# A change to a kernel

A Trainium2 kernel in raw Bass. Each change is traced through the code before it is run; then its result is given, and at the end why.

## The inputs

From the reference program:

~~~python
D_MODEL = 1024
BATCH = 1
SEQ = 256
DEPTH = 2
N_MIXERS = 2
N_ATTN_LAYERS = (DEPTH + 1) // 2
N_GDN_LAYERS = DEPTH // 2
D_FF = 2816
NORM_EPS = 1e-6
ATTN_Q_HEADS = 16
ATTN_KV_HEADS = 4
ATTN_HEAD_DIM = 64
ATTN_GROUP = ATTN_Q_HEADS // ATTN_KV_HEADS
WINDOW = 128
ATTN_BLOCK = 128
ROPE_DIM = ATTN_HEAD_DIM // 4
ROPE_THETA = 500000.0
ATTN_Q_W = ATTN_Q_HEADS * ATTN_HEAD_DIM
ATTN_KV_W = ATTN_KV_HEADS * ATTN_HEAD_DIM
ATTN_IN = ATTN_Q_W + 2 * ATTN_KV_W
GDN_HEADS = 8
GDN_DK = 128
GDN_DV = 128
GDN_CONV = 4
GDN_CHUNK = 64
GDN_QK_W = GDN_HEADS * GDN_DK
GDN_V_W = GDN_HEADS * GDN_DV
GDN_CONV_W = 2 * GDN_QK_W + GDN_V_W
GDN_IN = GDN_CONV_W + GDN_V_W + 2 * GDN_HEADS
kernel_name = "hybrid_swa_sink_gdn_macaron"
_drawn_inputs = setup_inputs
def setup_inputs(seed: int = 0) -> dict:
    key = jax.random.key(seed)
    ks = jax.random.split(key, 24)
    f32 = jnp.float32
    def nrm(k, shape, fan_in):
        return jax.random.normal(k, shape, f32) * (fan_in ** -0.5)
    def gain(k, shape):
        return 1.0 + 0.05 * jax.random.normal(k, shape, f32)
    x = jax.random.normal(ks[0], (BATCH, SEQ, D_MODEL), f32)
    positions = (jnp.arange(SEQ, dtype=jnp.int32)[None, :]
                 + jax.random.randint(ks[1], (BATCH, 1), 0, 4096, dtype=jnp.int32))
    dt = jnp.exp(jax.random.uniform(ks[17], (N_GDN_LAYERS, GDN_HEADS), f32, np.log(1e-3), np.log(1e-1)))
    return {
        "x": x,
        "positions": positions,
        "ffn1_norm": gain(ks[2], (DEPTH, D_MODEL)),
        "ffn1_w_gate_up": nrm(ks[3], (DEPTH, D_MODEL, 2 * D_FF), D_MODEL),
        "ffn1_w_down": nrm(ks[4], (DEPTH, D_FF, D_MODEL), D_FF),
        "mix_norm": gain(ks[5], (DEPTH, D_MODEL)),
        "ffn2_norm": gain(ks[6], (DEPTH, D_MODEL)),
        "ffn2_w_gate_up": nrm(ks[7], (DEPTH, D_MODEL, 2 * D_FF), D_MODEL),
        "ffn2_w_down": nrm(ks[8], (DEPTH, D_FF, D_MODEL), D_FF),
        "attn_w_in": nrm(ks[9], (N_ATTN_LAYERS, D_MODEL, ATTN_IN), D_MODEL),
        "attn_b_in": 0.02 * jax.random.normal(ks[10], (N_ATTN_LAYERS, ATTN_IN), f32),
        "attn_sinks": jax.random.normal(ks[11], (N_ATTN_LAYERS, ATTN_Q_HEADS), f32),
        "attn_w_out": nrm(ks[12], (N_ATTN_LAYERS, ATTN_Q_W, D_MODEL), ATTN_Q_W),
        "attn_b_out": 0.02 * jax.random.normal(ks[13], (N_ATTN_LAYERS, D_MODEL), f32),
        "gdn_w_in": nrm(ks[14], (N_GDN_LAYERS, D_MODEL, GDN_IN), D_MODEL),
        "gdn_conv_w": nrm(ks[15], (N_GDN_LAYERS, GDN_CONV, GDN_CONV_W), GDN_CONV),
        "gdn_A_log": jnp.log(jax.random.uniform(ks[16], (N_GDN_LAYERS, GDN_HEADS), f32, 1.0, 16.0)),
        "gdn_dt_bias": dt + jnp.log(-jnp.expm1(-dt)),
        "gdn_norm_w": gain(ks[18], (N_GDN_LAYERS, GDN_DV)),
        "gdn_w_out": nrm(ks[19], (N_GDN_LAYERS, GDN_V_W, D_MODEL), GDN_V_W),
        "final_norm": gain(ks[20], (D_MODEL,)),
    }
def setup_inputs(seed=0):
    import zlib
    import numpy as np
    out = dict(_drawn_inputs(seed))
    spreads = {}
    factors = {'gdn_norm_w': 2.681}
    for name, (base, spread) in spreads.items():
        noise = np.random.default_rng([zlib.crc32(name.encode()), seed]).standard_normal(out[name].shape)
        drawn = base * np.exp(spread * noise) if base else spread * noise
        out[name] = __import__('jax').numpy.asarray(drawn.astype(out[name].dtype))
    for name, factor in factors.items():
        out[name] = (out[name] * factor).astype(out[name].dtype)
    return out
~~~

## The kernel

This version passes the check below. Parts that the changes do not touch are left out, as marked.

~~~python
from contextlib import ExitStack
import numpy as np
import concourse.bass as bass
from concourse import mybir
ALU = mybir.AluOpType
ACT = mybir.ActivationFunctionType
F32 = mybir.dt.float32
F32R = mybir.dt.float32r
BF16 = mybir.dt.bfloat16
I32 = mybir.dt.int32
AX = mybir.AxisListType.X
P = 128
D = 1024
SEQ = 256
TT = SEQ // P
# ... lines 16 to 28 left out
MASKED = -1e30
GH, DK = 8, 128
HG = 4
NG = GH // HG
# ... lines 33 to 38 left out
GDN_IN_UNITS = 4 * NG * 2
# ... lines 40 to 50 left out
GDN_COLS = [part * D + g * HG * DK for g in range(NG) for part in range(4)]
# ... lines 52 to 75 left out
Q_FILL = FIRST_FILLS + sum(items[-1] + 2 <= Q_STEP for items in FILLS)
FILL_NO = [FIRST_FILLS + n + (2 if items[-1] + 2 > Q_STEP else 0) for n, items in enumerate(FILLS)]
OUTS = [(c, t) for c in range(2) for t in range(TT)]
OUT_LAST = [max(i for i, (t1, p) in enumerate(ITEMS) if t1 == t and p // HALF_PAIRS == c) for c, t in OUTS]
OUT_PV = [ITEM_FILL[i] + 1 for i in OUT_LAST]
OFF_STEP = OUT_LAST
SINK_STEP = [i + 1 for i in OUT_LAST]
INV_STEP = [i + 2 for i in OUT_LAST]
ROW_STEP = [i + 4 for i in OUT_LAST]
TURN_STEP = [i + 5 for i in OUT_LAST]
HI_STEP = [i + 6 for i in OUT_LAST]
LO_STEP = [i + 7 for i in OUT_LAST]
BIAS_STEP = 14
PIECE_STEP = {6: 0, 7: 4, 8: 8, 9: 12}
OUT_PARTS = {11: [(0, 1, 0, 0)], 12: [(0, 1, 0, 1)], 13: [(0, 1, 1, 0)], 14: [(0, 1, 1, 1)],
# ... lines 91 to 101 stand in the diff
TURN = [6.28125, 0.001935302734375, TWO_PI - 6.28125 - 0.001935302734375]
ROUND = 12582912.0
PI_BELOW = 3.1415925
INV_FREQ = THETA ** (-np.arange(0, 2 * ROT, 2, dtype=np.float32) / (2 * ROT))
def build(nc, x, positions, ffn1_norm, ffn1_w_gate_up, ffn1_w_down, mix_norm, ffn2_norm,
# ... lines 107 to 112 stand in the diff
        def sem(name):
            return ctx.enter_context(nc.semaphore(name))
        sb("to_grid_0", [P, 96])
        x_sb = sb("x_sb", [P, TT, D])
        xT_hi = sb("xT_hi", [P, KT, SEQ], F32R)
        xT_lo = sb("xT_lo", [P, KT, SEQ], F32R)
        w_raw = [sb(f"w_raw{i}", [P, UNIT]) for i in range(RING)]
        w_hi = [sb(f"w_hi{i}", [P, UNIT], F32R) for i in range(RING)]
        w_lo = [sb(f"w_lo{i}", [P, UNIT], F32R) for i in range(RING)]
        y_sb = sb("y_sb", [P, TT, D])
        ident = sb("ident", [P, P])
        diag_rstd = sb("diag_rstd", [P, TT, P])
        norm_cols = sb("norm_cols", [P, NORM_ROWS])
        conv_cols = sb("conv_cols", [P, CONV_ROWS])
        ssq = sb("ssq", [P, TT])
# ... lines 128 to 160 left out
            sm_sum = sb("sm_sum", [P, TT * PAIRS, 2], F32, att_mem)
            sm_total = sb("sm_total", [P, TT * PAIRS, 2], F32, att_mem)
            sm_inv = sb("sm_inv", [P, TT * PAIRS, 2], F32, att_mem)
            pos_i = sb("pos_i", [P, TT], I32, att_mem)
            pos_f = sb("pos_f", [P, TT], F32, att_mem)
            invf = sb("invf", [P, 8, ROT], F32, att_mem)
            ang = sb("ang", [P, 2, TT, 8 * ROT], F32, att_mem)
            turns = sb("turns", [P, 2, TT, 8 * ROT], F32, att_mem)
            sincos = sb("sincos", [P, 2, TT, 8, ROT], F32, att_mem)
            rot = [sb(f"rot{i}", [P, 8, ROT], F32, att_mem) for i in range(4)]
        with ExitStack() as gdn_mem:
            g_oT_hi = sb("g_oT_hi", [P, KT, SEQ], F32R, gdn_mem)
            g_oT_lo = sb("g_oT_lo", [P, KT, SEQ], F32R, gdn_mem)
            cT = [sb(f"{n}_T", [P, HG, SEQ], F32, gdn_mem) for n in "qkv"]
# ... lines 175 to 182 stand in the diff
            level = {b: sb(f"level{b}", [P, P], F32, gdn_mem) for b in LEVELS}
            AqkT = [sb(f"AqkT{t}", [P, HG, P], F32, gdn_mem) for t in range(TT)]
            norm_w = sb("norm_w", [P, DK], F32, gdn_mem)
            gates = sb("gates", [P, 10, TT, GH], F32, gdn_mem)
            sc = sb("sc", [P, 14, TT, HG], F32, gdn_mem)
            head_vec = sb("head_vec", [P, 3, GH], F32, gdn_mem)
            sb("to_grid_2", [P, 88], F32, gdn_mem)
            with ExitStack() as early:
                wba_hi = sb("wba_hi", [P, KT, P], F32R, early)
                wba_lo = sb("wba_lo", [P, KT, P], F32R, early)
                ba_T = sb("ba_T", [P, SEQ], F32, early)
                wba = sb("wba", [P, KT, 2 * GH], F32, early)
            with ExitStack() as late:
                Lm = [sb(f"Lm{t}", [P, HG, P], F32, late) for t in range(TT)]
# ... lines 197 to 201 left out
            X_of = [[X[t], Lm[t]] for t in range(TT)]
        bank = [ctx.enter_context(nc.psum_tensor(f"bank{i}", [P, BANK], F32)) for i in range(8)]
# ... lines 204 to 273 left out
        gate_dve = sem("gate_dve")
        gate_act = sem("gate_act")
        dec_psum = sem("dec_psum")
        conv_first = sem("conv_first")
        conv_sum = sem("conv_sum")
        conv_ready = sem("conv_ready")
        z_silu = sem("z_silu")
        z_ready = sem("z_ready")
        g_fill = sem("g_fill")
        g_evac_act = sem("g_evac_act")
        g_evac_k = sem("g_evac_k")
        k_scales = sem("k_scales")
        kq_inv = sem("kq_inv")
        kq_root = sem("kq_root")
        o_inv = sem("o_inv")
# ... lines 289 to 295 stand in the diff
        QK_psum = sem("QK_psum")
        A_ready = sem("A_ready")
        Aqk_ready = sem("Aqk_ready")
        X_ready = sem("X_ready")
        XT_psum = sem("XT_psum")
        XT_copied = sem("XT_copied")
        X_kept = sem("X_kept")
        A_packed = sem("A_packed")
        Y_psum = sem("Y_psum")
        Y_ready = sem("Y_ready")
        Z_psum = sem("Z_psum")
        U_psum = sem("U_psum")
        U_ready = sem("U_ready")
        W_psum = sem("W_psum")
        W_ready = sem("W_ready")
# ... lines 311 to 353 left out
        def _(sp):
            def load(u0, i, src):
                if u0 >= RING or looped(i):
                    wait_split(sp, u0 - RING, i)
                for half in range(2):
                    dst, s = src(half)
                    sp.dma_start(dst(w_raw[u0 % RING]), s).then_inc(raw_loaded[u0 % RING], 16)
            def gate_up(u0, i, w, kh, c):
                v = w.rearrange("(h t p) (g c n) -> h g c p t n", h=2, t=4, p=P, g=2, c=NCH)
                load(u0, i, lambda g: (
                    lambda raw: raw[:].rearrange("p (t g n) -> p t g n", t=4, g=2)[:, :, g, :], v[kh, g, c]))
            def first_part(u0, j):
                v = ffn1_w_gate_up[0].rearrange("(h t p) (g c n) -> h t c p g n", h=2, t=4, p=P, g=2, c=NCH)
                sp.dma_start(w_raw[u0][:, j * BANK:(j + 1) * BANK].rearrange("p (g n) -> p g n", g=2),
# ... lines 368 to 371 left out
            def columns(u0, w, kh, col):
                v = w.rearrange("(h s t p) n -> h s p t n", h=2, s=2, t=2, p=P)
                load(u0, 0, lambda s: (
                    lambda raw: raw[:, s * D:(s + 1) * D].rearrange("p (t n) -> p t n", t=2),
                    v[kh, s][:, :, col:col + BANK]))
            def ffn(f, w_gu, w_down):
                u = U_FFN[f]
                if f:
                    for kh in range(2):
                        gate_up(u + kh, 0, w_gu, kh, 0)
                def two_chunks(i):
                    for c in range(2):
                        for kh in range(2):
                            if u + 2 + 2 * c + kh >= FIRST or looped(i):
                                gate_up(u + 2 + 2 * c + kh, i, w_gu, kh, 2 * i + 1 + c)
                rounds(sp, f, two_chunks)
                for d in range(DOWN_UNITS):
                    rows(u + GU_UNITS + d, w_down, d)
# ... lines 390 to 395 stand in the diff
            load_x(1, 0)
            first_part(0, 2)
            first_part(0, 3)
            load_x(0, 1)
            first_part(1, 0)
            first_part(1, 1)
            load_x(1, 1)
            first_part(1, 2)
            first_part(1, 3)
            for j in range(4):
                first_part(2, j)
            ffn(0, ffn1_w_gate_up[0], ffn1_w_down[0])
            for n, col in enumerate(ATT_COLS):
                for kh in range(2):
                    columns(U_ATT + 2 * n + kh, attn_w_in[0], kh, col)
            for d in range(OUT_UNITS):
                rows(U_ATT_OUT + d, attn_w_out[0], d)
            ffn(1, ffn2_w_gate_up[0], ffn2_w_down[0])
# ... lines 414 to 419 stand in the diff
            ffn(3, ffn2_w_gate_up[1], ffn2_w_down[1])
            for t in range(TT):
                for half in range(2):
                    at = slice(half * BANK, (half + 1) * BANK)
                    if (t, half) != (1, 0):
                        sp.wait_ge(y_ready[t][half], 1)
                        sp.dma_start(out[0, t * P:(t + 1) * P, at], y_sb[:, t, at]).then_inc(out_stored, 16)
            sp.wait_ge(out_stored, 16 * 2 * TT)
        @block.gpsimd
        def _(pool):
            steps = [0]
            def after(ins):
                steps[0] += 1
                ins.then_inc(pool_step, 1)
                pool.wait_ge(pool_step, steps[0])
            after(pool.memset(ident[:], 0.0))
            pool.affine_select(ident[:], ident[:], pattern=[[-1, P]], compare_op=ALU.not_equal, fill=1.0,
                               base=0, channel_multiplier=1).then_inc(ident_ready, 1)
# ... lines 438 to 441 left out
            pool.tensor_copy(ident_bf[:], ident[:])
            after(pool.memset(score_mask[:], 0.0))
            pool.affine_select(score_mask[:, 0, :], score_mask[:, 0, :], pattern=[[1, P]],
                               compare_op=ALU.is_gt, fill=MASKED, base=0, channel_multiplier=-1)
            pool.affine_select(score_mask[:, 1, :], score_mask[:, 1, :], pattern=[[-1, P]],
                               compare_op=ALU.is_ge, fill=MASKED, base=0,
                               channel_multiplier=1).then_inc(a_mask, 1)
            def rotate(v, t, heads):
                r1, r2 = v[:, :, 0:ROT], v[:, :, ROT:2 * ROT]
                sin, cos = sincos[:, 0, t, 0:heads, :], sincos[:, 1, t, 0:heads, :]
                m = [r[:, 0:heads, :] for r in rot]
                pool.tensor_tensor(m[0], r1, cos, ALU.mult)
                pool.tensor_tensor(m[1], r2, sin, ALU.mult)
                pool.tensor_tensor(m[2], r2, cos, ALU.mult)
                after(pool.tensor_tensor(m[3], r1, sin, ALU.mult))
                pool.tensor_tensor(r1, m[0], m[1], ALU.subtract)
                return pool.tensor_tensor(r2, m[2], m[3], ALU.add)
            pool.wait_ge(rope_ready, 1)
            for t in range(TT):
                pool.wait_ge(q_biased, TT + t + 1)
                rotate(y_sb[:, t, BANK:D].rearrange("p (h d) -> p h d", d=DH), t, BANK // DH).then_inc(q_rot, 1)
                pool.wait_ge(q_rot, TT + t + 1)
            pool.wait_ge(unit_done, U_GDN)
# ... lines 465 to 475 stand in the diff
            for b in LEVELS:
                pool.memset(level[b][:], 1.0)
            after(pool.memset(block_columns(level1[:], 1, 0), -1.0))
            views = [(1, block_columns(level1[:], 1, 0)[:, :, 0], lambda sign: [[2 * sign, P // 2]])]
            for b in LEVELS:
                views.append((0, level[b][:].rearrange("p (n b) -> p n b", b=b),
                              lambda sign, b=b: [[b * sign, P // b], [0, b]]))
            for first, v, pattern in views:
                z = pool.affine_select(v, v, pattern=pattern(-1), compare_op=ALU.is_ge,
                                       fill=0.0, base=-first, channel_multiplier=1)
            after(z)
            for (first, v, pattern), last in zip(views, [1] + [b - 1 for b in LEVELS]):
                z = pool.affine_select(v, v, pattern=pattern(1), compare_op=ALU.is_ge,
                                       fill=0.0, base=last, channel_multiplier=-1)
            z.then_inc(g_masks, 1)
            pool.wait_ge(g_loaded, 16 * G_LOADS)
            nl = len(LEVELS)
            for g in range(NG):
                if g:
                    pool.wait_ge(O_psum, TT * g)
                else:
                    pool.wait_ge(ba_psum, 1)
# ... lines 498 to 503 stand in the diff
                        pool.tensor_copy(A_odd[t][n][:].rearrange("p (n b) -> p n b", b=b),
                                         block_columns(AT[t].rearrange("p h n -> p (h n)"), b, 1)).then_inc(A_packed, 1)
                for n, b in enumerate(LEVELS):
                    x, y = n % 2, (n + 1) % 2
                    for t in range(TT):
                        pool.wait_ge(X_ready, TT * ((nl + 1) * g + n) + t + 1)
                        if n == 0:
                            pool.wait_ge(X_odd, TT * g + t + 1)
                            pool.wait_ge(g_fill, FILLS_G * g + FILL_AQK + t + 1)
                        else:
                            pool.wait_ge(X_kept, TT * (nl * g + n - 1) + t + 1)
                        pool.tensor_copy(next_halves(X_of[t][y], b, 1),
                                         by_next(half_of(X_of[t][x], 1), b)).then_inc(X_kept, 1)
                for t in range(TT):
                    pool.wait_ge(z_silu, TT * g + t + 1)
                    pool.tensor_tensor(y_sb[:, t, 0:HG * DK].rearrange("p (h n) -> p h n", h=HG), y_sb[:, t, 0:HG * DK].rearrange("p (h n) -> p h n", h=HG),
                                       norm_w[:].unsqueeze(1).broadcast_to([P, HG, DK]),
# ... lines 521 to 526 left out
        def _(act):
            def split_hi(u0, i=0):
# ... lines 529 to 531 left out
                act.activation(w_hi[u0 % RING][:], w_raw[u0 % RING][:], ACT.Copy).then_inc(hi_ready, 1)
            def parts_hi(u0):
                for j in range(4):
                    act.wait_ge(part_loaded[u0][j], 16)
                    at = slice(j * BANK, (j + 1) * BANK)
                    act.activation(w_hi[u0][:, at], w_raw[u0][:, at], ACT.Copy).then_inc(
                        part_hi if j < 3 else hi_ready, 1)
            def piece_hi_part(n, j):
# ... lines 540 to 543 left out
                act.activation(w_hi[u0 % RING][:, at], w_raw[u0 % RING][:, at], ACT.Copy).then_inc(
# ... lines 545 to 550 left out
            def enter_hi(e, ns=range(4)):
                for n in ns:
                    t, half = quarters(e)[n]
                    act.wait_ge(xT_psum, 4 * e + n + 1)
                    for j in range(4):
                        kt = 4 * half + j
                        z = act.activation(xT_hi[:, kt, t * P:(t + 1) * P],
                                           bank[ENTER_BANKS[t] + half][:, j * P:(j + 1) * P], ACT.Copy,
                                           scale=norm_cols[:, norm_col(e, kt):norm_col(e, kt) + 1])
                    z.then_inc(xT_hi_ready, 1)
            def hT_hi_part(f, j, i):
                act.wait_ge(hT_psum, NCH * f + j + 1 + 2 * i)
                act.activation(hT_hi[:, bass.ds((j + 2 * i) * BANK, BANK)], bank[4 + j % 2][:],
                               ACT.Copy).then_inc(hT_hi_ready, 1)
# ... lines 565 to 577 left out
            def ffn(f):
# ... lines 579 to 589 left out
                if f == 3:
                    act.wait_ge(unit_done, U_FFN[3])
                    act.dma_start(final_w[:], final_norm.rearrange("(o n) -> o n", o=1).broadcast_to([P, D])
# ... lines 593 to 596 left out
                if f == 0:
                    act.wait_ge(cols_psum, 2)
                    act.activation(conv_cols[:], bank[5][:, 0:CONV_ROWS], ACT.Copy).then_inc(conv_cols_ready, 1)
# ... lines 600 to 621 left out
            act.activation(norm_cols[:], bank[7][:, 0:NORM_ROWS], ACT.Copy).then_inc(cols_ready, 1)
            act.wait_ge(cols_ready, 1)
            act.wait_ge(xT_psum, 1)
            for j in range(4):
                act.activation(xT_hi[:, j, 0:P], bank[FIRST_BANKS[j]][:, 0:P], ACT.Copy,
# ... lines 627 to 630 left out
                act.activation(w_hi[0][:, at], w_raw[0][:, at], ACT.Copy).then_inc(first_hi if j < 3 else hi_ready, 1)
# ... lines 632 to 634 left out
            act.dma_start(b_in[:], attn_b_in[0:1, :].broadcast_to([P, 3 * BANK])).then_inc(a_loaded, 16)
            act.dma_start(b_out[:], attn_b_out[0:1, :].broadcast_to([P, D])).then_inc(a_loaded, 16)
            act.dma_start(sink[:], attn_sinks[0:1, :].broadcast_to([P, HQ])).then_inc(a_loaded, 16)
# ... lines 638 to 642 left out
            def att_evac(f, dst, src):
                act.wait_ge(a_fill, f + 1)
                act.activation(dst, src, ACT.Copy).then_inc(a_evac, 1)
# ... lines 646 to 656 left out
            for s in range(STEPS + 3):
                for n, (c, t) in enumerate(OUTS):
                    if s == HI_STEP[n]:
                        act.wait_ge(oT_psum, n + 1)
                        act.activation(a_oT_hi[:, 4 * c:4 * c + 4, t * P:(t + 1) * P],
                                       bank[2 * c + t][:].rearrange("p (k n) -> p k n", k=4),
                                       ACT.Copy).then_inc(o_hi_ready, 1)
# ... lines 664 to 701 left out
            act.dma_start(wba[:], gdn_w_in[0].rearrange("(t p) n -> p t n", p=P)[:, :, 4 * D:4 * D + 2 * GH]
                          ).then_inc(g_loaded, 16)
            act.dma_start(head_vec[:, 0, :], gdn_A_log[0:1, :].broadcast_to([P, GH])).then_inc(g_loaded, 16)
            act.dma_start(head_vec[:, 1, :], gdn_dt_bias[0:1, :].broadcast_to([P, GH])).then_inc(g_loaded, 16)
            act.dma_start(norm_w[:], gdn_norm_w[0:1, :].broadcast_to([P, DK])).then_inc(g_loaded, 16)
# ... lines 707 to 709 left out
            act.activation(wba_hi[:, :, 0:2 * GH], wba[:], ACT.Copy).then_inc(wba_hi_ready, 1)
            def conv(g, part, meanwhile=None):
                n = 4 * g + part
                act.wait_ge(unit_done, U_GDN + 2 * n + 2)
                for b in range(2):
                    for h in (2 * b, 2 * b + 1):
                        col = (CONV - 1) * 24 + part * 8 + HG * g + h
                        z = act.activation(cT[part][:, h, :], bank[CONV_BANKS[part][b]][:, (h % 2) * SEQ:(h % 2 + 1) * SEQ],
                                           ACT.Copy, scale=conv_cols[:, col:col + 1])
# ... lines 719 to 728 left out
            def squares(g, f, row, signal):
                t = f % 2
                act.wait_ge(g_fill, FILLS_G * g + f + 1)
# ... lines 732 to 735 left out
            def g_copy(g, f, dst):
                act.wait_ge(g_fill, FILLS_G * g + f + 1)
                act.activation(dst, bank[4 + f % 2][:].rearrange("p (h n) -> p h n", h=HG),
                               ACT.Copy).then_inc(g_evac_act, 1)
            def copy(ready, value, dst, b, signal):
                act.wait_ge(ready, value)
                act.activation(dst, bank[b][:].rearrange("p (h n) -> p h n", h=HG), ACT.Copy).then_inc(signal, 1)
            for g in range(NG):
                def b_and_a():
                    act.wait_ge(ba_psum, 1)
                    act.activation(ba_T[:], bank[6][:, 0:SEQ], ACT.Copy).then_inc(ba_ready, 1)
                def k_scaled():
                    act.wait_ge(k_scales, g + 1)
                    for h in range(HG):
                        z = act.activation(k_dec[:, h, :], bank[4][:, h * DK:(h + 1) * DK], ACT.Copy,
                                           scale=gates[:, 4, 0, HG * g + h:HG * g + h + 1])
                    z.then_inc(g_evac_k, 1)
                    for h in range(HG):
                        z = act.activation(k_w[:, h, :], bank[5][:, h * DK:(h + 1) * DK], ACT.Copy,
                                           scale=sc[:, 6, 1, h:h + 1])
                    z.then_inc(g_evac_k, 1)
                    for t in range(TT):
                        g_copy(g, FILL_A + t, AT[t])
                conv(g, 0, b_and_a if g == 0 else None)
                if g == 0:
                    act.wait_ge(gate_dve, 3)
                    act.activation(gates[:, 7], gates[:, 0], ACT.Exp, scale=-1.0).then_inc(gate_act, 1)
                    act.activation(gates[:, 8], gates[:, 6], ACT.Exp).then_inc(gate_act, 1)
# ... lines 764 to 769 stand in the diff
                conv(g, 1)
                for t in range(TT):
                    squares(g, t, 0, g_evac_act)
                for t in range(TT):
                    act.wait_ge(decay_diff, TT * g + t + 1)
                    act.activation(Lm[t][:], Lm[t][:], ACT.Exp, scale=-1.0).then_inc(decay_exp, 1)
                act.activation(spare[:], norm_cols[:, 0:1], ACT.Sqrt)
                for t in range(TT):
                    squares(g, FILL_K + t, 1, kq_ssq)
                act.wait_ge(kq_inv, g + 1)
                act.activation(sc[:, RHO:RK + 1], sc[:, 2:4], ACT.Sqrt).then_inc(kq_root, 1)
                conv(g, 2, k_scaled)
                split_hi(U_GDN + 8 * g + 9)
                for t in range(TT):
                    act.wait_ge(g_fill, FILLS_G * g + FILL_XO + t + 1)
                    act.activation(XT[t][:, 0:2, :], bank[4 + t][:, 0:2 * P].rearrange("p (h n) -> p h n", h=2),
                                   ACT.Copy).then_inc(g_evac_act, 1)
# ... lines 787 to 795 left out
                for n in range(1, nl):
                    for t in range(TT):
                        act.wait_ge(XT_psum, TT * ((nl - 1) * g + n - 1) + t + 1)
                        act.activation(XT[t][:, 0:2, :], bank[XT_BANK[t]][:, 0:2 * P].rearrange("p (h n) -> p h n", h=2),
                                       ACT.Copy).then_inc(XT_copied, 1)
                    if n <= TT:
                        t = n - 1
                        act.wait_ge(g_fill, FILLS_G * g + FILL_V + t + 1)
                        for h in range(HG):
                            z = act.activation(v_beta[:, t, h, :], bank[4 + t][:, h * DK:(h + 1) * DK], ACT.Copy,
# ... lines 806 to 814 left out
                for t in range(TT):
                    act.wait_ge(O_ready, TT * g + t + 1)
                    for h in range(HG):
                        z = act.activation(AT[t][:, h, :], Lm[t][:, h, :], ACT.Square, accum_out=sc[:, 8, t, h:h + 1])
# ... lines 819 to 822 left out
                for t in range(TT):
                    act.wait_ge(g_fill, FILLS_G * g + FILL_O + t + 1)
                    act.activation(g_oT_hi[:, HG * g:HG * (g + 1), t * P:(t + 1) * P],
                                   bank[4 + t][:].rearrange("p (h n) -> p h n", h=HG),
                                   ACT.Copy).then_inc(o_hi_ready, 1)
# ... lines 828 to 836 left out
            def final_scale(t, half):
# ... lines 838 to 840 left out
                act.activation(y_sb[:, t, at], y_sb[:, t, at], ACT.Copy,
# ... lines 842 to 853 left out
        def _(dve):
# ... lines 855 to 926 left out
            def enter(e, factor, scaled=False):
                if scaled:
                    for t in range(TT):
# ... lines 930 to 933 left out
                        dve.tensor_scalar(diag_rstd[:, t, :], ident[:], rstd[:, t:t + 1], None,
# ... lines 935 to 1050 left out
            for s in range(STEPS + 4):
# ... lines 1052 to 1059 left out
                for n, (c, t) in enumerate(OUTS):
# ... lines 1061 to 1071 left out
                    if s == ROW_STEP[n]:
                        dve.wait_ge(pv_done, OUT_PV[n])
                        dve.tensor_tensor(
                            y_sb[:, t, c * BANK:(c + 1) * BANK].rearrange("p (h d) -> p h d", d=DH),
                            bank[2 * c + t][:].rearrange("p (h d) -> p h d", d=DH),
                            sm_inv[:, four, :].rearrange("p i h -> p (i h)").unsqueeze(2).broadcast_to([P, 8, DH]),
# ... lines 1078 to 1106 left out
            dve.tensor_tensor(wba_lo[:, :, 0:2 * GH], wba[:], wba_hi[:, :, 0:2 * GH].bitcast(F32),
# ... lines 1108 to 1132 left out
            for g in range(NG):
                hs = slice(HG * g, HG * (g + 1))
                conv(g, 0)
                if g == 0:
# ... lines 1137 to 1139 left out
                    gate(dve.tensor_tensor(gates[:, 5], ba[:, :, GH:2 * GH],
                                           head_vec[:, 1, :].unsqueeze(1).broadcast_to([P, TT, GH]), ALU.add))
                    dve.wait_ge(gate_dve, gate(dve.tensor_copy(gates[:, 0], ba[:, :, 0:GH])))
                    gate(dve.scalar_tensor_tensor(gates[:, 6], gates[:, 5], -1.0, gates[:, 5], ALU.mult, ALU.min))
                    dve.wait_ge(gate_act, 4)
                    dve.wait_ge(gate_dve, gate(dve.tensor_scalar(gates[:, 7], gates[:, 7], 1.0, None, ALU.add)))
                    gate(dve.reciprocal(gates[:, 0], gates[:, 7]))
                    dve.wait_ge(gate_dve, gate(dve.scalar_tensor_tensor(
                        gates[:, 6], gates[:, 5], 0.0, gates[:, 9], ALU.max, ALU.add)))
                    assert gate(dve.scalar_tensor_tensor(
                        gates[:, 1], gates[:, 6], -1.0, head_vec[:, 2, :].unsqueeze(1).broadcast_to([P, TT, GH]),
                        ALU.mult, ALU.mult)) == GATE_G
                    split_lo(U_GDN + 5)
                    dve.wait_ge(dec_psum, 2)
                    sums = bank[6][:, 0:2 * TT * GH].rearrange("p (s t h) -> p s t h", s=2, t=TT)
                    dve.wait_ge(gate_dve, gate(dve.tensor_copy(gates[:, 2], sums[:, 0])))
                    gate(dve.tensor_tensor(gates[:, 5], sums[:, 1], gates[:, 2], ALU.subtract))
# ... lines 1157 to 1165 stand in the diff
                for n in range(6, 8):
                    split_lo(U_GDN + 8 * g + n)
                dve.wait_ge(g_evac_act, EVACS_G * g + 2)
                dve.wait_ge(kq_ssq, TT * (g + 1))
                dve.tensor_scalar(sc[:, 2], sc[:, 0], float(DK), float(DK) * EPS, ALU.mult, ALU.add)
                after(dve.tensor_scalar(sc[:, 3], sc[:, 1], EPS, None, ALU.add))
                dve.reciprocal(sc[:, 2:4], sc[:, 2:4]).then_inc(kq_inv, 1)
                dve.wait_ge(kq_root, g + 1)
                after(dve.tensor_tensor(sc[:, 4], sc[:, RK], gates[:, 0, :, hs], ALU.mult))
                after(dve.tensor_tensor(sc[:, 5], sc[:, 4], sc[:, RK], ALU.mult))
# ... lines 1176 to 1182 stand in the diff
                                                     sc[:, 5, t, h:h + 1], Lm[t][:, h, :], ALU.mult, ALU.mult)
                    z.then_inc(A_ready, 1)
                for t in range(TT):
                    dve.wait_ge(A_ready, TT * g + t + 1)
                    dve.wait_ge(X_odd, TT * g + t + 1)
                    after(dve.tensor_tensor(first_halves(t, 0), even_odd(Y[t][:], 0),
                                            even_odd(level1[:].unsqueeze(1).broadcast_to([P, HG, P]), 0), ALU.mult))
                    dve.tensor_tensor(first_halves(t, 0), first_halves(t, 0),
                                      even_odd(ident[:].unsqueeze(1).broadcast_to([P, HG, P]), 0),
                                      ALU.add).then_inc(X_ready, 1)
                conv(g, 2)
                split_lo(U_GDN + 8 * g + 8)
                for t in range(TT):
                    dve.wait_ge(QK_psum, TT * g + t + 1)
                    dve.tensor_tensor(Lm[t][:].rearrange("p h n -> p (h n)"), bank[QK_BANK[t]][:],
                                      Lm[t][:].rearrange("p h n -> p (h n)"), ALU.mult).then_inc(Aqk_ready, 1)
                nl = len(LEVELS)
                for n, b in enumerate(LEVELS):
                    for t in range(TT):
                        dve.wait_ge(Y_psum, TT * (nl * g + n) + t + 1)
                        dve.tensor_tensor(Y[t][:, 0:2, :],
                                          bank[Y_BANK[t]][:, 0:2 * P].rearrange("p (h n) -> p h n", h=2),
                                          level[b][:].unsqueeze(1).broadcast_to([P, 2, P]),
# ... lines 1206 to 1213 left out
                dve.tensor_copy(Lm[0][:].rearrange("p h n -> p (h n)"), bank[O_BANK[0]][:]).then_inc(O_ready, 1)
                dve.wait_ge(QS_psum, g + 1)
                for h in range(HG):
                    z = dve.tensor_scalar(Lm[1][:, h, :], bank[QS_BANK][:, h * P:(h + 1) * P],
                                          gates[:, 3, 1, HG * g + h:HG * g + h + 1], None, ALU.mult)
# ... lines 1219 to 1221 left out
                dve.tensor_tensor(Lm[1][:].rearrange("p h n -> p (h n)"),
                                  Lm[1][:].rearrange("p h n -> p (h n)"), bank[O_BANK[1]][:],
# ... lines 1224 to 1231 left out
                for t in range(TT):
                    dve.wait_ge(z_ready, TT * g + t + 1)
                    for h in range(HG):
                        z = dve.scalar_tensor_tensor(Lm[t][:, h, :], Lm[t][:, h, :], sc[:, 10, t, h:h + 1],
# ... lines 1236 to 1280 left out
        def _(pe):
# ... lines 1282 to 1290 left out
            def enter(e, n):
# ... lines 1292 to 1298 left out
                for j in range(4):
# ... lines 1300 to 1307 left out
                    else:
                        z = pe.transpose(dst, src, ident[:])
                z.then_inc(xT_psum, 1)
            def in_unit(u0, i, kh, banks, e=None):
# ... lines 1312 to 1314 left out
                for t in range(TT):
                    if e is not None and (e or kh or t):
                        pe.wait_ge(xT_lo_ready, 4 * e + quarters(e).index((t, kh)) + 1)
                    for j in range(4):
# ... lines 1319 to 1325 left out
                        z = products(bank[banks[t]][:], xT(4 * kh + j, t), ring(u0, slice(j * BANK, (j + 1) * BANK)),
                                     start=(kh == 0 and j == 0), stop=(kh == 1 and j == 3))
                        if e == 0 and kh == 0 and t == 0 and j != 1:
# ... lines 1329 to 1331 left out
                    if e and kh == 0:
                        enter(e, 2 + t)
            def gate_chunk(f, j, i):
# ... lines 1335 to 1337 left out
                for kh in range(2):
                    in_unit(u + kh, i, kh, gu_banks(j), E_FFN[f] if j == 0 else None)
            def h_transposes(f, j, i):
                c = NCH * f + j
                pe.wait_ge(h_ready, 2 * c + 2 + 4 * i)
                for k in range(2):
                    for t in range(TT):
                        z = pe.transpose(bank[4 + j % 2][:, k * SEQ + t * P:k * SEQ + (t + 1) * P],
                                         h_row[j % 2][:, t, k * P:(k + 1) * P], ident[:])
# ... lines 1347 to 1370 left out
            def ffn(f, e_next):
                gate_chunk(f, 0, 0)
                if f == 0:
                    pe.wait_ge(conv_loaded, 16)
                    pe.transpose(bank[5][:, 0:CONV_ROWS], conv_rows,
                                 ident[0:CONV_ROWS, 0:CONV_ROWS]).then_inc(cols_psum, 1)
# ... lines 1377 to 1388 left out
            def warm(count):
                for n in range(count):
                    pe.transpose(bank[5][:, 0:P], ident[:], ident[:])
# ... lines 1392 to 1394 left out
            pe.transpose(bank[7][:, 0:NORM_ROWS], norm_rows, ident[0:NORM_ROWS, 0:NORM_ROWS]).then_inc(cols_psum, 1)
# ... lines 1396 to 1402 left out
            def a_fill4(f, sources):
                b = a_bank(f)
                for n, s in enumerate(sources):
                    z = pe.transpose(b[:, n * P:(n + 1) * P], s, ident[:])
                z.then_inc(a_fill, 1)
            def q_part(ms):
                for m in ms:
                    kh, t, j = m // 8, m // 4 % 2, m % 4
                    if m % 8 == 0:
                        wait_split(pe, U_ATT + 4 + kh)
                    z = products(bank[ATT_BANKS[2][t]][:], xT(4 * kh + j, t),
                                 ring(U_ATT + 4 + kh, slice(j * BANK, (j + 1) * BANK)),
                                 start=(kh == 0 and j == 0), stop=(kh == 1 and j == 3))
# ... lines 1416 to 1428 left out
            def o_transposes_att(n):
                c, t = OUTS[n]
                pe.wait_ge(o_row, n + 1)
                for m in range(4):
                    z = pe.transpose(bank[2 * c + t][:, m * P:(m + 1) * P],
                                     y_sb[:, t, c * BANK + m * P:c * BANK + (m + 1) * P], ident[:])
# ... lines 1435 to 1439 left out
            for n in range(2):
                for kh in range(2):
                    in_unit(U_ATT + 2 * n + kh, 0, kh, ATT_BANKS[n], E_ATT if n == 0 else None)
# ... lines 1443 to 1452 left out
            for s in range(STEPS):
                if s < len(ITEMS):
# ... lines 1455 to 1461 left out
                    pe.matmul(both, ident_bf[:], mask.unsqueeze(1).broadcast_to([P, 2, keys]), start=True, stop=False)
# ... lines 1463 to 1506 left out
            def g_transposes(g, f, source):
# ... lines 1508 to 1517 left out
                for h in range(2 if f // TT == FILL_XO // TT else HG):
                    z = pe.transpose(bank[4 + t][:, h * P:(h + 1) * P], source(t, h), ident[:])
                z.then_inc(g_fill, 1)
            def channel_unit(u0, kh, banks, e=None, part=range(4 * HG)):
                wait_split(pe, u0)
                if e is not None:
                    pe.wait_ge(xT_lo_ready, 4 * e + quarters(e).index((TT - 1, kh)) + 1)
                for m in part:
                    h, j = m // 4, m % 4
                    kt = 4 * kh + j
                    z = products(bank[banks[h // 2]][:, (h % 2) * SEQ:(h % 2 + 1) * SEQ],
# ... lines 1529 to 1531 left out
                                 skip_group_check=True)
                    if m == 4 * HG - 1:
                        z.then_inc(unit_done, 1)
            def between(g, n, behind):
                if g < NG - 1:
# ... lines 1537 to 1548 left out
            def o_transposes(g):
                for t in range(TT):
                    pe.wait_ge(O_final, TT * g + t + 1)
                    g_transposes(g, FILL_O + t, lambda t, h: Lm[t][:, h, :])
            q_T, k_T, v_T = cT
            nl = len(LEVELS)
            for g in range(NG):
# ... lines 1556 to 1569 left out
                        z = products(bank[6][:, 0:SEQ], (wba_hi[:, kt, :], wba_lo[:, kt, :]),
                                     (xT_hi[:, kt, :], xT_lo[:, kt, :]), start=(kt == 0), stop=(kt == KT - 1))
                    z.then_inc(ba_psum, 1)
                channel_unit(u + 2, 0, CONV_BANKS[1])
                if g == 0:
                    pe.wait_ge(ba_ready, 1)
                    for t in range(TT):
                        z = pe.transpose(bank[7][:, tile[t]], ba_T[:, tile[t]], ident[:])
                    z.then_inc(dec_psum, 1)
                channel_unit(u + 3, 1, CONV_BANKS[1])
                if g == 0:
                    pe.wait_ge(gate_dve, GATE_G)
                    pe.wait_ge(g_masks, 1)
                    n = TT * GH
                    pe.matmul(bank[6][:, 0:n], upper[:], gates[:, 1].rearrange("p t h -> p (t h)"),
# ... lines 1585 to 1601 stand in the diff
                    channel_unit(u + 4 + kh, kh, CONV_BANKS[2])
                pe.wait_ge(conv_ready, 3 * g + 2)
                for t in range(TT):
                    g_transposes(g, FILL_K + t, lambda t, h: k_T[:, h, tile[t]])
# ... lines 1606 to 1612 stand in the diff
                    g_transposes(g, FILL_A + t, lambda t, h: Y[t][:, h, :])
                in_unit(u + 7, 0, 1, (0, 1))
                for t in range(TT):
                    pe.wait_ge(X_ready, TT * (nl + 1) * g + t + 1)
                    pe.wait_ge(X_odd, TT * g + t + 1)
                    g_transposes(g, FILL_XO + t, lambda t, p: pair(half_of(X[t], 1), p))
                pe.wait_ge(conv_sum, HG * (3 * g + 3))
                for t in range(TT):
                    heads(QK_BANK[t], lambda h: q_T[:, h, tile[t]],
                          lambda h: k_T[:, h, tile[t]]).then_inc(QK_psum, 1)
                for n, b in enumerate(LEVELS):
                    for t in range(TT):
                        x = X_of[t][n % 2]
                        pe.wait_ge(X_ready, TT * ((nl + 1) * g + n) + t + 1)
                        pe.wait_ge(A_packed, TT * (nl * g + n) + t + 1)
# ... lines 1628 to 1630 left out
                        if n:
                            for p in range(HG // 2):
                                z = pe.transpose(bank[XT_BANK[t]][:, p * P:(p + 1) * P], pair(half_of(x, 1), p), ident[:])
                            z.then_inc(XT_psum, 1)
                    if n == 0:
                        for t in range(TT):
                            pe.wait_ge(Aqk_ready, TT * g + t + 1)
                            g_transposes(g, FILL_AQK + t, lambda t, h: Lm[t][:, h, :])
# ... lines 1639 to 1677 left out
            pe.wait_ge(O_ready, TT * NG - 1)
            for d in range(OUT_UNITS):
                if d == 1:
                    o_transposes(NG - 1)
# ... lines 1682 to 1689 left out
def kernel(**inputs):
# ... lines 1691 to 1694 left out
    for name in _INS:
        a = np.ascontiguousarray(inputs[name])
        arrays[f"in_{name}"] = a
        args.append(nc.dram_tensor(f"in_{name}", a.shape, mybir.dt.from_np(a.dtype), kind="ExternalInput").ap())
    args.append(nc.dram_tensor("out_0", _OUT, F32, kind="ExternalOutput").ap())
# ... lines 1700 to 1702 left out
~~~

## The check

Each version is built for the chip and then run in the instruction-level simulator with its race detector on. The run must end, and the outputs must be finite and agree with the reference within bounds. A version can fail by a data race, a semaphore race, a deadlock, NaN or inf, wrong values, a read of memory that it has not written, or a refusal by the build. The simulator fills memory that was never written with NaN and refuses most reads of bytes that still belong to an earlier tile.

## Change 1, to the kernel above

~~~diff
--- before.py
+++ after.py
@@ -91,11 +91,12 @@
              15: [(1, 1, 0, 0)], 16: [(1, 1, 0, 1)], 17: [(1, 1, 1, 0), (0, 0, 0, 0), (0, 0, 0, 1)],
              18: [(1, 1, 1, 1), (0, 0, 1, 0), (0, 0, 1, 1)]}
 CONV_BANKS = [(0, 1), (2, 3), (6, 7)]
-R_BANK, KK_BANK, QK_BANK = [0, 1], [2, 3], [6, 7]
+KK_BANK, QK_BANK = [2, 3], [6, 7]
 Y_BANK, Z_BANK, XT_BANK = [2, 3], [2, 3], [6, 7]
 EARLY_Q, LATE_O = 2 * (len(LEVELS) - 1), 11
 U_BANK, O_BANK, W_BANK, S_BANK, QS_BANK = [2, 6], [7, 3], 3, 6, 2
 RHO, RK = 12, 13
+R_BEFORE = [10, 15]
 FILL_Q, FILL_K, FILL_A, FILL_XO, FILL_AQK, FILL_V, FILL_X, FILL_O, FILLS_G = range(0, 18, 2)
 EVACS_G = 12
 TWO_PI = 2 * np.pi
@@ -107,6 +108,7 @@
           ffn2_w_gate_up, ffn2_w_down, attn_w_in, attn_b_in, attn_sinks, attn_w_out, attn_b_out,
           gdn_w_in, gdn_conv_w, gdn_A_log, gdn_dt_bias, gdn_norm_w, gdn_w_out, final_norm, out):
     ctx = ExitStack()
+    cum_dram = nc.dram_tensor("cum_dram", (TT * GH, P), F32).ap()
     with ctx:
         def sb(name, shape, dt=F32, where=ctx):
             return where.enter_context(nc.sbuf_tensor(name, shape, dt))
@@ -175,8 +177,7 @@
             v_beta = sb("v_beta", [P, TT, HG, DK], F32, gdn_mem)
             k_dec = sb("k_dec", [P, HG, DK], F32, gdn_mem)
             k_w = sb("k_w", [P, HG, DK], F32, gdn_mem)
-            ident_g = sb("ident_g", [P, P], BF16, gdn_mem)
-            future = sb("future", [P, P], BF16, gdn_mem)
+            cum_T = sb("cum_T", [TT * GH, P], F32, gdn_mem)
             upper = sb("upper", [P, P], F32, gdn_mem)
             ones = sb("ones", [P, P], F32, gdn_mem)
             level1 = sb("level1", [P, P], F32, gdn_mem)
@@ -289,7 +290,11 @@
         o_root = sem("o_root")
         kq_ssq = sem("kq_ssq")
         X_odd = sem("X_odd")
-        R_psum = sem("R_psum")
+        cum_psum = sem("cum_psum")
+        cum_ready = sem("cum_ready")
+        cum_stored = sem("cum_stored")
+        R_loaded = [sem(f"R_loaded{t}") for t in range(TT)]
+        decay_masked = sem("decay_masked")
         decay_diff = sem("decay_diff")
         decay_exp = sem("decay_exp")
         KK_psum = sem("KK_psum")
@@ -390,6 +395,15 @@
             def load_x(t, half):
                 at = slice(half * BANK, (half + 1) * BANK)
                 sp.dma_start(x_sb[:, t, at], x[0, t * P:(t + 1) * P, at]).then_inc(x_loaded[t][half], 16)
+            def load_R(g):
+                if g:
+                    sp.wait_ge(g_fill, FILLS_G * (g - 1) + FILL_O + TT)
+                else:
+                    sp.wait_ge(cum_stored, 16)
+                for t in range(TT):
+                    r = cum_dram[t * GH + HG * g:t * GH + HG * (g + 1), :].rearrange("(o h) n -> o (h n)", o=1)
+                    sp.dma_start(Lm[t][:].rearrange("p h n -> p (h n)"),
+                                 r.broadcast_to([P, HG * P])).then_inc(R_loaded[t], 16)
             load_x(0, 0)
             first_part(0, 0)
             first_part(0, 1)
@@ -414,6 +428,9 @@
             ffn(2, ffn1_w_gate_up[1], ffn1_w_down[1])
             for n, col in enumerate(GDN_COLS):
                 for kh in range(2):
+                    for g in range(NG):
+                        if 2 * n + kh == R_BEFORE[g]:
+                            load_R(g)
                     columns(U_GDN + 2 * n + kh, gdn_w_in[0], kh, col)
             for d in range(OUT_UNITS):
                 rows(U_GDN_OUT + d, gdn_w_out[0], d)
@@ -465,11 +482,7 @@
             pool.memset(wba_hi[:].bitcast(F32), 0.0)
             pool.memset(wba_lo[:].bitcast(F32), 0.0).then_inc(wba_zero, 1)
             pool.memset(ones[:], 1.0)
-            pool.tensor_copy(ident_g[:], ident[:])
-            pool.memset(future[:], 0.0)
             after(pool.memset(upper[:], 1.0))
-            pool.affine_select(future[:], future[:], pattern=[[-1, P]], compare_op=ALU.is_ge, fill=-MASKED,
-                               base=0, channel_multiplier=1)
             pool.affine_select(upper[:], upper[:], pattern=[[1, P]], compare_op=ALU.is_ge, fill=0.0,
                                base=0, channel_multiplier=-1)
             after(pool.memset(level1[:], 0.0))
@@ -498,6 +511,10 @@
                 for t in range(TT):
                     pool.tensor_copy(first_halves(t, 1), even_odd(ident[:].unsqueeze(1).broadcast_to([P, HG, P]), 1)
                                      ).then_inc(X_odd, 1)
+                for t in range(TT):
+                    pool.wait_ge(decay_exp, TT * g + t + 1)
+                    pool.affine_select(Lm[t][:], Lm[t][:], pattern=[[0, HG], [-1, P]], compare_op=ALU.is_ge,
+                                       fill=0.0, base=0, channel_multiplier=1).then_inc(decay_masked, 1)
                 for n, b in enumerate(LEVELS):
                     for t in range(TT):
                         pool.wait_ge(g_evac_act, EVACS_G * g + 2 + t + 1)
@@ -764,6 +781,10 @@
                     act.activation(head_vec[:, 2, :], head_vec[:, 0, :], ACT.Exp).then_inc(gate_act, 1)
                     act.wait_ge(gate_act, 3)
                     act.activation(gates[:, 9], gates[:, 8], ACT.Ln, bias=1.0).then_inc(gate_act, 1)
+                    act.wait_ge(cum_psum, 1)
+                    act.activation(cum_T[:], bank[7][0:TT * GH, 0:P], ACT.Copy).then_inc(cum_ready, 1)
+                    act.wait_ge(cum_ready, 1)
+                    act.dma_start(cum_dram, cum_T[:]).then_inc(cum_stored, 16)
                     act.wait_ge(gate_dve, 9)
                     act.activation(gates[:, 3], gates[:, 2], ACT.Exp).then_inc(gate_act, 1)
                     act.activation(gates[:, 4], gates[:, 5], ACT.Exp).then_inc(gate_act, 1)
@@ -1157,9 +1178,9 @@
                     dve.wait_ge(gate_act, 6)
                 conv(g, 1, False)
                 for t in range(TT):
-                    dve.wait_ge(R_psum, TT * g + t + 1)
+                    dve.wait_ge(R_loaded[t], 16 * (g + 1))
                     for h in range(HG):
-                        z = dve.tensor_scalar(Lm[t][:, h, :], bank[R_BANK[t]][:, h * P:(h + 1) * P],
+                        z = dve.tensor_scalar(Lm[t][:, h, :], Lm[t][:, h, :],
                                               gates[:, 2, t, HG * g + h:HG * g + h + 1], 0.0,
                                               ALU.subtract, ALU.max)
                     z.then_inc(decay_diff, 1)
@@ -1176,7 +1197,7 @@
                 dve.scalar_tensor_tensor(sc[:, 6], sc[:, 5], -1.0, gates[:, 3, :, hs],
                                          ALU.mult, ALU.mult).then_inc(k_scales, 1)
                 for t in range(TT):
-                    dve.wait_ge(decay_exp, TT * g + t + 1)
+                    dve.wait_ge(decay_masked, TT * g + t + 1)
                     dve.wait_ge(KK_psum, TT * g + t + 1)
                     for h in range(HG):
                         z = dve.scalar_tensor_tensor(Y[t][:, h, :], bank[KK_BANK[t]][:, h * P:(h + 1) * P],
@@ -1585,17 +1606,11 @@
                               start=True, stop=True)
                     pe.matmul(bank[6][:, n:2 * n], ones[:], gates[:, 1].rearrange("p t h -> p (t h)"),
                               start=True, stop=True).then_inc(dec_psum, 1)
+                    pe.matmul(bank[7][0:n, 0:P], gates[:, 1].rearrange("p t h -> p (t h)"), upper[:],
+                              start=True, stop=True).then_inc(cum_psum, 1)
                 pe.wait_ge(conv_ready, 3 * g + 1)
                 for t in range(TT):
                     g_transposes(g, t, lambda t, h: q_T[:, h, tile[t]])
-                for t in range(TT):
-                    for h in range(HG):
-                        pe.matmul(bank[R_BANK[t]][:, h * P:(h + 1) * P],
-                                  gates[:, 1, t, HG * g + h:HG * g + h + 1].broadcast_to([P, P]), upper[:],
-                                  start=(h == 0), stop=False, skip_group_check=True)
-                    pe.matmul(bank[R_BANK[t]][:].rearrange("p (h n) -> p h n", h=HG), ident_g[:],
-                              future[:].unsqueeze(1).broadcast_to([P, HG, P]), start=False, stop=True,
-                              skip_group_check=True).then_inc(R_psum, 1)
                 if g == 0:
                     pe.wait_ge(gate_dve, GATE_G + 2)
                 for kh in range(2):
@@ -1606,7 +1621,6 @@
                 for t in range(TT):
                     heads(KK_BANK[t], lambda h: k_T[:, h, tile[t]],
                           lambda h: k_T[:, h, tile[t]]).then_inc(KK_psum, 1)
-                pe.wait_ge(decay_diff, TT * (g + 1))
                 in_unit(u + 6, 0, 0, (0, 1))
                 for t in range(TT):
                     pe.wait_ge(A_ready, TT * g + t + 1)
~~~

### Trace

1. The diff, hunk by hunk.
   - Constants: `R_BANK` (banks 0, 1) goes and `R_BEFORE = [10, 15]` comes.
   - Top of `build`: DRAM scratch `cum_dram`, 16 x 128 fp32.
   - SBUF: `ident_g` and `future` (256 B each per partition) go; `cum_T` [16, 128] fp32 (512 B) comes.
   - Semaphores: `R_psum` goes; `cum_psum`, `cum_ready`, `cum_stored`, `R_loaded[0..1]`, `decay_masked` come.
   - SP: `load_R(g)` broadcasts four DRAM rows into `Lm[t]`, before unit 10 for g=0 and unit 15 for g=1.
   - Pool: the `future`/`ident_g` set-up goes; an `affine_select` on `Lm[t]` follows `decay_exp`.
   - ACT: copies bank 7 [0:16, 0:128] to `cum_T` and stores it.
   - DVE: `decay_diff` reads `Lm` instead of banks 0/1; the A product waits for `decay_masked`.
   - PE: a cumulative matmul into bank 7; the R matmuls go, and so does the `decay_diff` wait before unit u+6.

2. Values. `cum_T[t*8+h, n]` is the sum over k of `gates[k,1,t,h] * upper[k,n]`, and `upper` is 1 where n >= k. That is the sum the old R matmul gave on every partition. For g=1, t=1 the rows are 12 to 15, matching `t * GH + HG * g`. For n <= p the difference is nonnegative and the exponential is as before. For n > p the old 1e30 gave exp(-1e30)=0; now the difference is nonpositive, `max 0` makes it 0, exp gives 1, and the select `p - n >= 0` puts 0 there. The diagonal stays. Values agree.

3. Legality. Matmul: stationary [128, 16], moving [128, 128] fp32, output on 16 partitions of one bank, 512 B per row. The ACT copy reads PSUM and the DMA reads SBUF. Pool touches only SBUF `Lm`. Space is unchanged: 512 B out, 512 B in.

4. Does `load_R(0)` overwrite the `early` buffers beneath `Lm`? It waits `cum_stored` 16, which follows `cum_ready`, then `cum_psum`. On PE the cumulative matmul comes after the `ba_psum` products, which read `wba_hi/lo`, and after the `ba_T` transposes. DVE's reads of `wba` fed those products. The chain orders them. DRAM write before read is closed by `sp.wait_ge(cum_stored, 16)`, a full 16.

5. Can SP stall in a cycle? DVE waits `R_loaded` before `split_lo` of units 6 and 7. SP reaches `load_R(0)` after loading unit 9, which waits for the split of 9 - RING. RING's value is left out. ACT's `conv(g, 0)` waits `unit_done` U_GDN+2, and DVE's `split_lo(U_GDN + 5)` follows; slots of units 0 and 1 serving units 4 and 5 suggest RING = 4. Unit 9 would then need split 5, which comes before R. Unit 10 would need split 6, which comes after R, and `R_BEFORE[0]` sits exactly there. A ring of 3 would deadlock, but the printed pattern speaks for 4.

6. For g=1, `load_R(1)` waits `g_fill` 16*0+14+2 = 16, the end of `o_transposes(0)`, the last reader of `Lm` in group 0. `LATE_O = 11` is printed, but `between` is left out. Issuing those transposes before unit 15 is wanted would be consistent. `R_loaded[t]` goes to 16, then 32, one semaphore per tile, so increments cannot mix.

7. Masking chain: DVE `decay_diff`, ACT `decay_exp`, Pool `decay_masked`, DVE A product. Pool reaches its wait after the X_odd copies, and its later `A_packed` work needs Y, which follows. There is no cycle. The select is in place, element for element, so each Q7 core touches only its own partitions.

8. Removed waits. Units u+6, u+7 write banks 0, 1. Their old DVE R reads are gone; the q conv reads of those banks are behind `conv_ready` 3g+1. Losing the `decay_diff` wait exposes nothing printed.

9. Bank 7 before the cumulative matmul: `ba` is read by DVE into `gates[:, 5]` and `gates[:, 0]`, both before `GATE_G`, and PE waits `gate_dve, GATE_G`. The first write is safe.

10. Bank 7 after it: who holds PE until ACT has read [0:16, 0:128]? The next writer is `channel_unit(u + 4, 0, CONV_BANKS[2])` with banks (6, 7); m = 8 gives h = 2, so `banks[h // 2]` is bank 7, columns 0:256, all partitions. It overlaps the bytes ACT copies. PE's waits between are `conv_ready` 1, any in `g_transposes` for q, `gate_dve` GATE_G + 2, and `wait_split(u + 4)`.

11. Test each against ACT's `act.activation(cum_T[:], bank[7]...)`. The gate count is 3 by `gates[:, 6]`, then 4, 5, 6, and 7 = GATE_G, so GATE_G + 2 = 9, DVE's two steps after `dec_psum` 2. Up to that step, DVE waits for nothing from ACT after `gate_act` 4, which is the `Ln` before the copy, except the hi half of unit 5 (step 12). `conv_ready` 1 belongs to part 0, whose ACT work is in `conv(g, 0)`, before the copy.

12. Could the hi split of u+4 lie after the copy on ACT? DVE's `split_lo(U_GDN + 5)` stands before gate steps 8 and 9, and needs the hi half of unit 5. ACT waits `gate_dve, 9` before `conv(g, 1)`, with no split printed between. If the hi split of 5 were in `conv(g, 1)`, the passing code would deadlock. Units 4 and 5 are therefore split before the copy, so `wait_split` gives no order either.

13. `cum_ready` is waited on by ACT alone, and `cum_stored` by SP alone. The lines in `g_transposes` are left out, but it is unchanged by the diff and cannot name the new semaphores; for f = 0, 1 it guards banks 4, 5, and ACT's next evacuation, `squares`, comes after `conv(g, 1)`. The old `GATE_G + 2` wait covers the `sums` reads of bank 6 by DVE, not the new read of bank 7 by ACT. The Trainium skill's page on PSUM says a TensorE write and a ScalarE read in one bank and quadrant are not arbitrated and must be semaphore-guarded by bank.

14. Weighing. In time, ACT usually copies soon after `cum_psum`, while PE has eight transposes and half a unit first, so values would likely stay right. The order is nevertheless missing. The first fault forecast is the unordered pair on bank 7 between ACT's `cum_T` copy and unit u+4's h = 2 products. The deadlock in step 5 depends on an unseen constant and ranks lower.

Verdict before the run: it fails with a data race (chance of passing: 24 in 100).

### Result

The version failed with a data race.

~~~text
PsumBankConflict: PSUM bank conflict (core 0): PE WRITE(bank7) and the earlier Activation READ(bank7) both use PSUM bank 7, partitions 0-31, and nothing orders them: the earlier instruction is Activation instruction #420 and engine PE is only synchronized with Activation instructions through #419.
Prior Instruction I-1605 : ACT Activation wait:S[cum_psum]>=1 out=[dt.float32@cum_T_set:[[128, 16], [1, 128]]] in=[dt.float32@bank7_set:[[512, 16], [1, 128]], 0, 1, 0] func=ActivationFunctionType.Copy  update:S[cum_ready]++1
Current Instruction I-6059 :  PE Matmult out=[dt.float32@bank7_set:[[512, 128], [1, 256]]] in=[dt.float32r@xT_hi_set:[[2048, 128], [1, 256]], dt.float32r@w_hi1_set+256:[[2048, 128], [1, 128]]] start_tensor_calc=True stop_tensor_calc=False tile_size=(128, 128) tile_position=(0, 0) 
~~~

## Trying a fix

Steps 10 to 12 found this fault: I-1605 is the `cum_T` copy, Activation #420, and I-6059 opens unit u+4's h = 2 products in bank 7, with PE synchronized only through #419. A repair can make PE wait for `cum_ready` before that unit.

~~~diff
--- before.py
+++ after.py
@@ -1614,4 +1614,5 @@
                 if g == 0:
                     pe.wait_ge(gate_dve, GATE_G + 2)
+                    pe.wait_ge(cum_ready, 1)
                 for kh in range(2):
                     channel_unit(u + 4 + kh, kh, CONV_BANKS[2])
~~~

`cum_ready` rises when the copy completes, so every later write of bank 7 follows that read. The copy needs only `cum_psum`, already raised by PE, and gate steps before it, so the wait should close no cycle. The bank is rewritten in group 0 only after this wait, and the count stays 1. The remaining risk is a fault hidden behind this one: the place of `load_R(1)` against the left-out `between`, or the reuse of `Lm` memory by the DMA. Chance of passing: 82 in 100.

The patched version passed the check.

The run confirms that the order PE lacked was the fault and that `load_R` closes no cycle in the simulator; the patched version was not run on a chip. The patch cures the fault and keeps the whole change. In unit u + 4 the items m = 0 to 7 write bank 6 alone, so the wait need not stand before the whole unit: it could also stand before m = 8.

## Why change 1 failed

The deciding rule is the one in the Trainium skill's page on PSUM: two engines on one bank and quadrant need a semaphore between them. Before the change, the reads of bank 7 printed for this stretch were DVE's reads of `ba`, which PE's wait for `GATE_G` covers. The definition of `ba` is left out; that it views bank 7 is inferred from the transposes of `ba_T` into that bank.

The skill's page says the hardware does not arbitrate: an overlap raises an error and corrupts reads, so a chip would be harmed whenever timing lets the two meet. How often that happens was not run.

The trace in hindsight. The forecast was right. Steps 10 and 11 decided it, and both hold: bank 7 is rewritten at h = 2, and PE's wait at 9 reaches back only to `gate_act` 4.

Step 5 guessed RING, and its possible deadlock is settled: the patched version, with the same load order, passed. Step 6 rested on the left-out `between` and is settled likewise for the simulator. Step 12 inferred the place of the splits of units 4 and 5 from lines partly left out, and step 13 the unseen waits of `g_transposes`; PE's missing order against the copy agrees with both. The patched version has no second fault that the check reports.

To carry over. When a change adds an access to a PSUM bank and quadrant that another engine also uses, check that a semaphore, directly or through a chain of waits, orders the two accesses; an older wait through a third engine may reach back only to an instruction before the new one.
